# A change to a kernel

A Trainium2 kernel in raw Bass. Each change is traced through the code before it is run; then its result is given, and at the end why.

## The inputs

From the reference program:

~~~python
D_MODEL = 2048
BATCH = 1
SEQ = 256
DEPTH = 2
N_MIXERS = 4
EPS = 1e-6
SSM_D_INNER = 2 * D_MODEL
SSM_HEAD_DIM = 64
SSM_N_HEADS = SSM_D_INNER // SSM_HEAD_DIM
SSM_N_GROUPS = 8
SSM_HEADS_PER_GROUP = SSM_N_HEADS // SSM_N_GROUPS
SSM_D_STATE = 128
SSM_CONV = 4
SSM_CHUNK = 128
SSM_CONV_DIM = SSM_D_INNER + 2 * SSM_N_GROUPS * SSM_D_STATE
SSM_IN_DIM = SSM_D_INNER + SSM_CONV_DIM + SSM_N_HEADS
NSA_N_HEADS = 16
NSA_HEAD_DIM = D_MODEL // NSA_N_HEADS
NSA_KV_GROUPS = 4
NSA_HEADS_PER_GROUP = NSA_N_HEADS // NSA_KV_GROUPS
NSA_KV_DIM = NSA_KV_GROUPS * NSA_HEAD_DIM
NSA_CMP_STRIDE = 16
NSA_CMP_BLOCK = 2 * NSA_CMP_STRIDE
NSA_CMP_HIDDEN = 256
NSA_SEL_BLOCK = 64
NSA_TOP_N = 16
NSA_WINDOW = 512
NSA_Q_BLOCK = 32
NSA_IN_DIM = NSA_N_HEADS * NSA_HEAD_DIM + 6 * NSA_KV_DIM + 3 * NSA_N_HEADS
NSA_FORCE = 1e4
GDN_QK_HEADS = 16
GDN_V_HEADS = 32
GDN_HEAD_DIM = 128
GDN_KEY_DIM = GDN_QK_HEADS * GDN_HEAD_DIM
GDN_VAL_DIM = GDN_V_HEADS * GDN_HEAD_DIM
GDN_CONV = 4
~~~

The reference program's inputs, by name, type and shape:

~~~text
x: float32 [1, 256, 2048]
mix_norm: float32 [2, 2048]
ffn_norm: float32 [2, 2048]
ssm_w_in: float32 [1, 2048, 10304]
ssm_conv_w: float32 [1, 4, 6144]
ssm_conv_b: float32 [1, 6144]
ssm_dt_bias: float32 [1, 64]
ssm_a_log: float32 [1, 64]
ssm_d: float32 [1, 64]
ssm_norm: float32 [1, 4096]
ssm_w_out: float32 [1, 4096, 2048]
nsa_w_in: float32 [1, 2048, 5168]
nsa_q_norm: float32 [1, 128]
nsa_k_norm: float32 [1, 128]
nsa_cmp_pos: float32 [1, 32, 128]
nsa_cmp_k_w1: float32 [1, 4096, 256]
nsa_cmp_k_w2: float32 [1, 256, 128]
nsa_cmp_v_w1: float32 [1, 4096, 256]
nsa_cmp_v_w2: float32 [1, 256, 128]
nsa_w_out: float32 [1, 2048, 2048]
gdn_w_in: float32 [0, 2048, 12352]
gdn_conv_w: float32 [0, 4, 8192]
gdn_a_log: float32 [0, 32]
gdn_dt_bias: float32 [0, 32]
gdn_norm: float32 [0, 128]
gdn_w_out: float32 [0, 4096, 2048]
sgu_w_in: float32 [0, 2048, 8192]
sgu_norm: float32 [0, 4096]
sgu_w_s: float32 [0, 16, 128, 128]
sgu_b_s: float32 [0, 16, 128]
sgu_w_out: float32 [0, 4096, 2048]
ffn_w_gu: float32 [2, 2048, 11264]
ffn_conv_w: float32 [2, 3, 5632]
ffn_conv_b: float32 [2, 5632]
ffn_w_down: float32 [2, 5632, 2048]
~~~

## The kernel

This version passes the check below. Parts that the changes do not touch are left out, as marked.

~~~python
from contextlib import ExitStack
import numpy as np
import concourse.bass as bass
from concourse import mybir
P = 128
T = 256
L = 128
D_TILES = 2048 // P
RING = 4
UNIT = 8
EPS = 1e-6
GROUPS = 8
GH = 8
HD = 64
XT_G = 4
HEADS = GROUPS * GH
S_TILES = XT_G * GROUPS
FFN_TILES = 5632 // P
KVG = 4
HPG = 4
# ... lines 21 to 27 stand in the diff
F32R = mybir.dt.float32r
ACT = mybir.ActivationFunctionType
ALU = mybir.AluOpType
AX = mybir.AxisListType
UNITS_OF = {16: [8, 8], 32: [8, 8, 8, 8], 44: [8, 7, 7, 8, 7, 7]}
CONST = {}
# ... lines 34 to 41 left out
class Phase:
    def __init__(self, before, blocks, tiles, dram, first_tile=0, per_body=2, banks=None, together=1, first_banks=None):
        self.unit0 = before.unit0 + before.units if before else 0
        self.tile0 = before.tile0 + before.tiles if before else 0
        self.blocks, self.tiles, self.dram, self.first = blocks, tiles, dram, first_tile
        self.cuts = UNITS_OF[blocks]
        self.units = tiles * len(self.cuts)
        self.per_body = per_body
        self.body = per_body * len(self.cuts)
        self.n = tiles // per_body
        self.banks = banks or [(self.tile0 + k) % 2 for k in range(per_body)]
        self.bank_age = len(banks) if banks else 2
        self.first_banks = first_banks
        cuts = range(len(self.cuts))
        self.order = [(k, c) for k in range(per_body) for c in cuts]
        self.first_order = sorted(self.order, key=lambda u: (u[0] // together, u[1] == cuts[-1]) if together > 1 else u)
        assert self.n == 1 or (self.body % RING == 0 and per_body % 2 == 0)
        self.sizes = [self.cuts[c] for k, c in self.order]
    def plan(self, i):
# ... lines 61 to 78 stand in the diff
    with ctx:
        def sb(name, shape, dt=F32, on=None):
            return (on or ctx).enter_context(nc.sbuf_tensor(name, shape, dt))
        def sem(name):
            return ctx.enter_context(nc.semaphore(name))
        raw = sb("raw", [P, RING, UNIT * P])
        w_hi = sb("w_hi", [P, RING, UNIT * P], F32R)
        w_lo = sb("w_lo", [P, RING, UNIT * P], F32R)
        resid = sb("resid", [P, D_TILES, T])
        xn = sb("xn", [P, D_TILES, 2 * T], F32R)
        cst = sb("cst", [P, N_CONST])
        ones = sb("ones", [P, P])
        ident = sb("ident", [P, P])
        eps = sb("eps", [P, 2])
# ... lines 93 to 118 left out
        with ExitStack() as st:
            hid = sb("hid", [P, FFN_TILES, 2 * T], F32R, st)
            gpad = sb("gpad", [P, 2 + T], F32, st)
            gcv = sb("gcv", [P, T], F32, st)
            gact = sb("gact", [P, T], F32, st)
# ... lines 124 to 130 stand in the diff
            chid = sb("chid", [P, 4, KVG * NCMP], F32, st)
            w2 = sb("w2", [P, 4, P], F32, st)
            kvt = sb("kvt", [P, KVG, 4, P], F32, st)
            gate = sb("gate", [P, T], F32, st)
            gate_t = sb("gate_t", [P, 2, 48], F32, st)
            kcn = sb("kcn", [P, KVG * NCMP], F32, st)
            vcn = sb("vcn", [NCMP, KVG, P], F32, st)
# ... lines 138 to 144 left out
            mskc = sb("mskc", [P, 2, NCMP], F32, st)
            mx = sb("mx", [P, HPG, 6], F32, st)
            nm = sb("nm", [P, HPG, 6], F32, st)
            den = sb("den", [P, HPG, 6], F32, st)
            cf = sb("cf", [P, HPG, 6], F32, st)
            cin_f = [q[:, 8 * i:8 * i + 8].rearrange("p a t -> p (a t)")[:, 0:CMP_L * KVG * NCMP].rearrange(
# ... lines 151 to 156 stand in the diff
            krc = sb("krc", [P, KVG * NCMP], F32, st)
            q_st, qsq = q[:, 0:HPG], q[:, HPG:2 * HPG]
            prs = [pr2[:, 0], pr2[:, 1], q[:, 13:16].rearrange("p a t -> p (a t)").rearrange("p (b n) -> p b n", b=2)]
            pts = [pt[:], q[:, 9:13].rearrange("p (b a) t -> p b (a t)", b=2)]
            v_st = kv[:, 6:8].rearrange("p a t -> p (a t)")
        ps = [ctx.enter_context(nc.psum_tensor(f"ps{i}", [P, 2 * T], F32)) for i in range(8)]
        def bank(p, i, k):
            if p.first_banks and isinstance(i, int) and i == 0:
                return ps[p.first_banks[k]]
            return ps[p.banks[k % len(p.banks)]]
        cum_dram = nc.dram_tensor("cum_scratch", (HEADS, T), F32, kind="Internal").ap()
        raw_landed = [sem(f"raw_landed{i}") for i in range(RING)]
        unit_rounded = sem("unit_rounded")
        unit_split = sem("unit_split")
        unit_used = sem("unit_used")
        cross_copied = sem("cross_copied")
        tile_out = sem("tile_out")
        x_landed = [sem(f"x_landed{c}") for c in range(4)]
        consts_landed = sem("consts_landed")
        ones_set, ident_set, eps_set = sem("ones_set"), sem("ident_set"), sem("eps_set")
# ... lines 177 to 193 left out
        sq_half, sq_summed = sem("sq_half"), sem("sq_summed")
        gss_done, gstd_ready, grs_ready = sem("gss_done"), sem("gstd_ready"), sem("grs_ready")
        yn_ready, y_rounded, y_ready = sem("yn_ready"), sem("y_rounded"), sem("y_ready")
# ... lines 197 to 203 stand in the diff
        kqn_ready, vt_done, vt_ready = sem("kqn_ready"), sem("vt_done"), sem("vt_ready")
        gexp_ready, gsig_step, gt_done, gt_ready = sem("gexp_ready"), sem("gsig_step"), sem("gt_done"), sem("gt_ready")
        qsq_ready, qss_done, qstd_ready, rq_step = sem("qsq_ready"), sem("qss_done"), sem("qstd_ready"), sem("rq_step")
# ... lines 207 to 219 left out
        def bodies(eng, p, body):
            loop(eng, 0, p.n - 1, lambda i: body(i, (p.sizes * 3)[RING:]))
            end = p.unit0 + p.units - p.body + RING
            body(p.n - 1, [unit_sizes[w] if w < len(unit_sizes) else 0 for w in range(end, end + p.body)])
# ... lines 224 to 228 left out
        def norm_weight(n, m):
            at = CONST["ffn_norm" if n % 2 else "mix_norm"] + n // 2 * D_TILES
            return cst[:, bass.ds(m + at, 1)]
        def is_body(i, n):
            return isinstance(i, int) and i == n
# ... lines 234 to 242 left out
        def _(sp):
            def load(p):
                def body(i):
                    for v in range(p.body):
                        w = p.unit0 + v + i * p.body
# ... lines 248 to 253 stand in the diff
                        sp.dma_start(raw[:, slot, 0:n * P], p.dram[m, :, c0 * P:(c0 + n) * P]).then_inc(raw_landed[slot], 16)
                loop(sp, 0, p.n, body)
            for c in range(4):
                sp.dma_start(resid[:, 4 * c:4 * c + 4], x_in[:, 4 * c:4 * c + 4]).then_inc(x_landed[c], 16)
            for name in order:
                load(ph[name])
            p = ph["down1"]
            def store(m):
                sp.wait_ge(tile_out, p.tile0 + 1 + m)
                sp.dma_start(out[:, m], resid[:, m]).then_inc(out_stored, 16)
            loop(sp, 0, D_TILES, store)
            sp.wait_ge(out_stored, 16 * D_TILES)
        @block.scalar
        def _(act):
            act.dma_start(cst[:], consts_in).then_inc(consts_landed, 16)
            act.dma_start(hc[:], head_in).then_inc(consts_landed, 16)
            def round_unit(c, n, i=0, step=0):
                if not n:
                    return
                w, slot = c + i * step, c % RING
                act.wait_ge(raw_landed[slot], (c // RING + 1) * 16 + i * (step * 16 // RING))
                if c >= RING:
                    act.wait_ge(unit_used, w - RING + 1)
                act.activation(w_hi[:, slot, 0:n * P], raw[:, slot, 0:n * P], ACT.Copy).then_inc(unit_rounded, 1)
            def take_cross(p, i, k, n=T):
                t = p.tile0 + k + i * p.per_body
                end = next(v for v, ended in p.ends(i).items() if ended == k)
                act.wait_ge(unit_used, p.unit0 + end + 1 + i * p.body)
                if p.bank_age > 2 or p.first_banks:
                    act.wait_ge(tile_out, t - 1)
                act.activation(cross[:, (p.tile0 + k) % 2, 0:n], bank(p, i, k)[:, n:2 * n], ACT.Copy).then_inc(cross_copied, 1)
# ... lines 285 to 411 left out
            def ffn(l, p_gu, p_down):
                def body(j, nxt):
                    jj = j + l * FFN_TILES
                    gate_at = 2 if is_body(j, 0) else 1
                    for v in range(4):
# ... lines 417 to 421 left out
                        if v == gate_at + 1:
                            act.wait_ge(tile_out, p_gu.tile0 + 1 + 2 * j)
                            act.wait_ge(gate_act, jj)
                            act.activation(gcv[:], gpad[:, 2:2 + T], ACT.Identity,
                                           scale=cst[:, bass.ds(j * 3 + (CONST["ffn_conv_w"] + 3 * l * FFN_TILES + 2), 1)],
                                           bias=cst[:, bass.ds(j + (CONST["ffn_conv_b"] + l * FFN_TILES), 1)]).then_inc(gconv_begun, 1)
                        if v == 3:
                            act.wait_ge(gtap, jj * 2 + 2)
                            act.wait_ge(h_formed, jj)
                            act.activation(gact[:], gcv[:], ACT.Silu).then_inc(gate_act, 1)
                        if v == 3:
                            take_cross(p_gu, j, 1)
                            act.wait_ge(h_formed, jj + 1)
                            act.activation(hid[:, bass.ds(j, 1), 0:T], up[:].rearrange("p (o t) -> p o t", o=1), ACT.Copy).then_inc(hid_rounded, 1)
# ... lines 436 to 439 left out
            def plain_tiles(p, body_extra=None):
# ... lines 441 to 447 left out
                bodies(act, p, body)
            act.dma_start(w2[:], w_cmp2).then_inc(w2_landed, 16)
            plain_tiles(ph["kvc"])
            plain_tiles(ph["gates"])
            act.wait_ge(tile_out, ph["gates"].tile0 + 1)
            act.activation(gate[:], gate[:], ACT.Exp, scale=-1.0).then_inc(gexp_ready, 1)
            def cin_round(i):
# ... lines 455 to 492 stand in the diff
                for b in range(3):
                    for c in range(2):
                        rows = prc[:, u, c, 0:NCMP] if b == 0 else prs[u][:, b - 1, 0:L] if c == 0 else prs[u][:, b - 1, L:3 * L]
                        last = act.activation(rows, rows, ACT.Exp, scale=rq[:, c, h:h + 1],
                                              bias=nm[:, h, 2 * b + c:2 * b + c + 1], accum_out=den[:, h, 2 * b + c:2 * b + c + 1])
                last.then_inc(exp_done, 1)
            def pt0_copy(G, h):
                act.wait_ge(turned_p, G * HPG + (h + 1))
                act.activation(pts[h % 2][:, 0, 0:3 * L], ps[6][:, 0:3 * L], ACT.Copy)
                act.activation(pts[h % 2][0:NCMP, 0, 3 * L:4 * L], ps[6][0:NCMP, 3 * L:4 * L], ACT.Copy).then_inc(pt0_ready, 1)
            def o_round(G, h):
                act.wait_ge(o_done, G * HPG + (h + 1))
                act.activation(o_nsa[:, bass.ds(G * HPG + h, 1), 0:T], ps[4 + h % 2][:, 0:T].rearrange("p (o t) -> p o t", o=1),
                               ACT.Copy).then_inc(o_rounded, 1)
            def attend(G, v):
                if v == 0:
                    act.wait_ge(qss_done, G + 1)
                    act.wait_ge(exp_done, HPG * G)
                    act.activation(rq[:], ps[6][:, 0:2 * HPG].rearrange("p (c h) -> p c h", c=2), ACT.Sqrt,
                                   bias=eps[:, 1:2]).then_inc(qstd_ready, 1)
# ... lines 513 to 520 left out
            def q_body(g):
                p = ph["q"]
                for v in range(p.body):
                    round_unit(p.unit0 + RING + v, UNIT, g, p.body)
                    if v % 2:
# ... lines 526 to 535 stand in the diff
            q_bodies(act, q_body, attend)
            out_tiles(ph["nsa_out"], 3)
            ffn(1, ph["gu1"], ph["down1"])
        @block.tensor
        def _(pe):
            def gemm_unit(p, i, v, x, n=T):
                k, cut = p.plan(i)[v]
                k0, slot = sum(p.cuts[:cut]), (p.unit0 + v) % RING
                t = p.tile0 + k
                acc = bank(p, i, k)
                before = p.bank_age
                if p.first_banks and is_body(i, 1):
                    pe.wait_ge(tile_out, p.tile0)
                elif cut == 0 and not (p.first_banks and is_body(i, 0)) and (not isinstance(i, int) or t + i * p.per_body >= before):
                    pe.wait_ge(tile_out, t - before + 1 + i * p.per_body)
                slots = [(k0 + b, slice(b * P, (b + 1) * P)) for b in range(p.sizes[v])]
                pe.wait_ge(unit_split, p.unit0 + v + 1 + i * p.body)
                for at in range(0, len(slots), 2):
                    pair = slots[at:at + 2]
                    for kb, cols in pair:
                        pe.matmul(acc[:, 0:2 * n], w_hi[:, slot, cols], x[:, kb, 0:2 * n], start=(kb == 0), stop=False)
# ... lines 557 to 579 stand in the diff
            def gemm_first(n, p):
                second = [c for k, c in p.plan(0)].index(1)
                for v in range(p.body):
# ... lines 583 to 589 left out
            def gemm(p, x, first=0, n=T):
                def body(i):
                    for v in range(p.body):
                        gemm_unit(p, i, v, x, n)
                loop(pe, first, p.n, body)
            pe.wait_ge(ones_set, 1)
            for c in range(4):
                pe.wait_ge(xsq_ready, c + 1)
                for m in range(4):
                    mm = pe.matmul(ps[2][:, 0:T], ones[:], xsq[c][:, m * T:(m + 1) * T], start=(c + m == 0), stop=(c + m == 6))
            mm.then_inc(ssum_done, 1)
            gemm_first(0, ph["dt"])
            pe.wait_ge(ident_set, 1)
            def turn_dt():
                pe.wait_ge(ncum_ready, 1)
                pe.wait_ge(wend_ready, 1)
                for a, src in enumerate((wcum[0:HEADS, 4, 0], wcum[0:HEADS, 4, 1], wcum[0:HEADS, 6, 0], wcum[0:HEADS, 6, 1],
                                         wcum[0:HEADS, 7, 0])):
                    mm = pe.transpose(ps[3][:, a * HEADS:(a + 1) * HEADS], src, ident[0:HEADS, 0:HEADS])
# ... lines 609 to 663 left out
            def ffn(l, p_gu, p_down):
                gemm_first(1 + 2 * l, p_gu)
                gemm(p_gu, xn, first=1)
                for v in range(p_down.body):
# ... lines 668 to 670 left out
                    gemm_unit(p_down, 0, v, hid)
                gemm(p_down, hid, first=1)
            ffn(0, ph["gu0"], ph["down0"])
# ... lines 674 to 704 stand in the diff
                for g in range(KVG):
                    for m in range(2):
                        mm = pe.matmul(ps[7][0:NCMP, g * P:(g + 1) * P], chid[:, 2 + m, g * NCMP:(g + 1) * NCMP], w2[:, 2 + m],
                                       start=(m == 0), stop=(m == 1))
                mm.then_inc(vcmp_done, 1)
            def turn_gates():
                pe.wait_ge(gsig_step, 2)
                pe.wait_ge(vcmp_out, 1)
                for c in range(2):
                    mm = pe.transpose(ps[7][:, c * 48:(c + 1) * 48], gate[0:48, c * L:(c + 1) * L], ident[0:48, 0:48])
                mm.then_inc(gt_done, 1)
            kvf = kv[:].rearrange("p a t -> p (a t)")
            def query_sums(G):
                pe.wait_ge(qsq_ready, HPG * (G + 1))
                pe.wait_ge(pt0_ready, HPG * G)
                for h in range(HPG):
                    for c in range(2):
                        a = c * HPG + h
                        mm = pe.matmul(ps[6][:, a:a + 1], qsq[:, h, c * L:(c + 1) * L], ones[:, 0:1], start=True, stop=True)
                mm.then_inc(qss_done, 1)
            def scores(G, h):
                pe.wait_ge(masked, G * HPG + h)
                pe.wait_ge(tile_out, ph["q"].tile0 + HPG + G * HPG)
# ... lines 728 to 746 left out
            def outputs(G, h):
                o, pth = ps[4 + h % 2], pts[h % 2]
                pe.wait_ge(staged, G + 1)
                pe.wait_ge(pt0_ready, G * HPG + (h + 1))
                pe.wait_ge(pt1_ready, G * HPG + (h + 1))
                if not isinstance(G, int) or G * HPG + h >= 2:
                    pe.wait_ge(o_ready, G * HPG + (h - 1))
# ... lines 754 to 756 left out
                for c in range(2):
                    mm = pe.matmul(o[:, c * L:(c + 1) * L], vcs[:], pth[0:NCMP, c, 3 * L:4 * L], start=False, stop=(c == 1))
                mm.then_inc(o_done, 1)
# ... lines 760 to 768 left out
            def q_body(g):
                if is_body(g, 1):
                    pe.wait_ge(k_ready, 5)
                for v in range(ph["q"].body):
                    gemm_unit(ph["q"], g, v, xn)
# ... lines 774 to 784 stand in the diff
                if v < 2:
                    pe.wait_ge(o_ready, UNIT)
                    gemm_unit(ph["nsa_out"], 0, v, o_nsa)
            q_bodies(pe, q_body, last_attend)
            pe.wait_ge(o_ready, D_TILES)
            for v in range(2, ph["nsa_out"].body):
# ... lines 791 to 794 left out
        def _(dve):
            TT, TS, STT = dve.tensor_tensor, dve.tensor_scalar, dve.scalar_tensor_tensor
            def split_unit(c, n, i=0, step=0):
                if not n:
                    return
                w, slot = c + i * step, c % RING
                dve.wait_ge(unit_rounded, w + 1)
                TT(w_lo[:, slot, 0:n * P], raw[:, slot, 0:n * P], w_hi[:, slot, 0:n * P].bitcast(F32), ALU.subtract).then_inc(unit_split, 1)
            def tile_sum(p, i, k, dst, n=T):
                dve.wait_ge(cross_copied, p.tile0 + k + 1 + i * p.per_body)
                summed = TT(dst, bank(p, i, k)[:, 0:n], cross[:, (p.tile0 + k) % 2, 0:n], ALU.add)
                if p.tile0 in SCALED:
                    summed.then_inc(raw_sum, 1)
                    dve.wait_ge(raw_sum, SCALED[p.tile0] + k + 1 + i * p.per_body)
                    TT(dst, dst, rstd[:] if len(dst.shape) == 2 else rstd[:].unsqueeze(1), ALU.mult).then_inc(tile_out, 1)
                else:
                    summed.then_inc(tile_out, 1)
# ... lines 812 to 988 left out
            def ffn(l, p_gu, p_down):
                dve.memset(gpad[:, 0:2], 0.0).then_inc(gpad_set, 1)
                dve.wait_ge(gpad_set, l + 1)
                def body(j, nxt):
                    jj = j + l * FFN_TILES
                    gate_at = 2 if is_body(j, 0) else 1
                    for v in range(4):
# ... lines 996 to 1008 left out
                        if v == 3:
                            dve.wait_ge(hid_ready, jj)
                            tile_sum(p_gu, j, 1, up[:])
                            dve.wait_ge(tile_out, p_gu.tile0 + 2 + j * 2)
# ... lines 1013 to 1021 left out
            def plain_tiles(p, dst):
                def body(i, nxt):
                    for v in range(p.body):
# ... lines 1025 to 1027 left out
                        if v in p.ends(i):
                            tile_sum(p, i, p.ends(i)[v], dst(i * p.per_body + p.ends(i)[v]))
                bodies(dve, p, body)
            plain_tiles(ph["kvc"], lambda m: kv[:, bass.ds(m, 1)].rearrange("p o t -> p (o t)"))
            plain_tiles(ph["gates"], lambda m: gate[:])
            TT(kqn[:], col("k_norm"), col("q_norm"), ALU.mult).then_inc(kqn_ready, 1)
            dve.wait_ge(gexp_ready, 1)
# ... lines 1035 to 1042 stand in the diff
                    a = CONST["pos"] + 16 * half
                    last = TT(cin_f[i][:, 16 * half:16 * half + 16, g],
                              kv[:, 4 * i + g].rearrange("p (n l) -> p l n", l=16)[:, :, half:half + NCMP],
                              cst[:, a:a + 16].unsqueeze(2).broadcast_to([P, 16, NCMP]), ALU.add)
                if g == KVG - 1:
                    last.then_inc(cin_formed, 1)
            def cin_rest(i):
                n = KVG * NCMP
# ... lines 1051 to 1082 stand in the diff
                dve.wait_ge(turned_p, G * HPG + h // 3)
                TT(prc[:, u, :, 0:NCMP], ps[2][:, 3 * L:3 * L + 2 * NCMP].rearrange("p (c n) -> p c n", c=2), mskc[:], ALU.add).then_inc(cmp_masked, 1)
                for b in range(2):
                    for c, cut in enumerate((slice(0, L), slice(L, 3 * L))):
                        last = dve.tensor_tensor_reduce(prs[u][:, b, cut], ps[2 + b][:, cut], msk[:, cut], 1.0, NEG,
                                                        ALU.add, ALU.max, mx[:, h, 2 * b + 2 + c:2 * b + 3 + c])
                last.then_inc(masked, 1)
                dve.wait_ge(cmp_masked, G * HPG + (h + 1))
                dve.tensor_reduce(mx[:, h, 0:2], prc[:, u], AX.X, ALU.max).then_inc(cmp_max, 1)
                dve.wait_ge(cmp_max, G * HPG + (h + 1))
                dve.wait_ge(masked, G * HPG + (h + 1))
                if h == 0:
                    dve.wait_ge(qstd_ready, G + 1)
                    dve.reciprocal(rq[:], rq[:]).then_inc(rq_step, 1)
# ... lines 1097 to 1099 left out
            def normalise(G, h):
# ... lines 1101 to 1105 left out
                dve.reciprocal(den[:, h], den[:, h]).then_inc(den_step, 1)
# ... lines 1107 to 1121 left out
            def o_rest(G, h):
                dve.wait_ge(o_rounded, G * HPG + (h + 1))
# ... lines 1124 to 1136 left out
            def q_body(g):
                p = ph["q"]
                for v in range(p.body):
                    split_unit(p.unit0 + RING + v, UNIT, g, p.body)
                    if v % 2:
                        if is_body(g, 0):
                            dve.wait_ge(kbc_done, 4)
                        else:
                            dve.wait_ge(scores_done, (g - 1) * HPG + (v // 2 + 1))
# ... lines 1146 to 1165 stand in the diff
                        dve.wait_ge(floor_set, 1)
            q_bodies(dve, q_body, attend)
            out_tiles(ph["nsa_out"], 3)
            ffn(1, ph["gu1"], ph["down1"])
        @block.gpsimd
        def _(pool):
            pool.memset(ones[:], 1.0).then_inc(ones_set, 1)
            pool.memset(ident[:], 0.0).then_inc(ident_zero, 1)
            pool.wait_ge(ident_zero, 1)
            pool.affine_select(out=ident[:], in_=ident[:], compare_op=ALU.not_equal, fill=1.0, base=0, pattern=[[-1, P]],
                               channel_multiplier=1).then_inc(ident_set, 1)
            def stream_squares(n, p):
                def ready(m):
                    pool.wait_ge(tile_out, p.tile0 + 1 + m)
# ... lines 1180 to 1198 left out
            def scan(g):
                pool.wait_ge(y_done, g)
                pool.dma_start(wcum[:].rearrange("p h c l -> p h (c l)"), cum_dram[bass.ds(g * GH, GH), :].partition_broadcast(P)).then_inc(cum_landed, 16)
                pool.dma_start(cex[:], cum_dram[bass.ds(g * GH, GH), L:T].partition_broadcast(P)).then_inc(cum_landed, 16)
# ... lines 1203 to 1209 left out
                def mask(c):
                    return pool.affine_select(out=wcum[:, :, c], in_=wcum[:, :, c], compare_op=ALU.is_ge, fill=NEG, base=0,
                                              pattern=[[0, GH], [1, L]], channel_multiplier=-1)
# ... lines 1213 to 1222 left out
            pool.wait_ge(mask_zero, 2)
            for a in (0, 2 * L):
                pool.affine_select(out=msk[:, a:a + L], in_=msk[:, a:a + L], compare_op=ALU.is_ge, fill=NEG, base=0,
# ... lines 1226 to 1231 stand in the diff
            pool.wait_ge(kbc_done, 4)
            def stage(G):
                pool.wait_ge(o_done, G * HPG)
                pool.tensor_copy(v_st, kvt[:, bass.ds(G, 1)].rearrange("p o a d -> p (o a d)"))
                pool.tensor_copy(vcs[:], vcn[:, bass.ds(G, 1)].rearrange("p o d -> p (o d)")).then_inc(staged, 1)
            def query_squares(g):
                for h in range(HPG):
                    pool.wait_ge(tile_out, ph["q"].tile0 + (h + 1) + g * HPG)
# ... lines 1240 to 1243 left out
            pool.wait_ge(vt_ready, 4)
# ... lines 1245 to 1251 left out
def blocks_of(w, order=None):
    k, m = w.shape[0] // P, w.shape[1] // P
    b = w.reshape(k, P, m, P).transpose(2, 1, 0, 3).reshape(m, P, k * P)
    return np.ascontiguousarray(b if order is None else b[order])
# ... lines 1256 to 1259 left out
def kernel(**inputs):
# ... lines 1261 to 1264 left out
    inner, state = S_TILES * P, GROUPS * P
# ... lines 1266 to 1268 left out
    for g in range(GROUPS):
        xs = slice(x_at + g * XT_G * P, x_at + (g + 1) * XT_G * P)
# ... lines 1271 to 1286 left out
    arrays = {
        "x_in": a["x"][0].reshape(T, D_TILES, P).transpose(2, 1, 0),
        "consts_in": consts,
        "head_in": np.stack([a["ssm_dt_bias"][0], a["ssm_a_log"][0]], axis=1),
        "w_ssm_in": ssm_in,
        "w_ssm_out": blocks_of(a["ssm_w_out"][0]),
        "w_gu0": blocks_of(a["ffn_w_gu"][0], gate_up),
        "w_gu1": blocks_of(a["ffn_w_gu"][1], gate_up),
        "w_down0": blocks_of(a["ffn_w_down"][0]),
        "w_down1": blocks_of(a["ffn_w_down"][1]),
        "w_nsa_in": nsa_in,
        "w_cmp": np.concatenate([blocks_of(a["nsa_cmp_k_w1"][0]), blocks_of(a["nsa_cmp_v_w1"][0])], axis=0),
        "w_cmp2": np.stack([a[n][0][m * P:(m + 1) * P] for n in ("nsa_cmp_k_w2", "nsa_cmp_v_w2") for m in range(2)], axis=1),
        "w_nsa_out": blocks_of(a["nsa_w_out"][0]),
    }
    arrays = {k: np.ascontiguousarray(v) for k, v in arrays.items()}
    assert arrays["consts_in"].shape == (P, N_CONST)
    nc = bacc.Bacc("TRN2", target_bir_lowering=False, num_devices=1)
# ... lines 1305 to 1310 left out
~~~

## The check

Each version is built for the chip and then run in the instruction-level simulator with its race detector on. The run must end, and the outputs must be finite and agree with the reference within bounds. A version can fail by a data race, a semaphore race, a deadlock, NaN or inf, wrong values, a read of memory that it has not written, or a refusal by the build. The simulator fills memory that was never written with NaN and refuses most reads of bytes that still belong to an earlier tile. The race detector takes semaphore waits and drains, with what follows from them, as order. Queue order serves between TensorE's matmuls and transposes, except in the row-tile case below; on another engine it does not order a compute instruction's write after an earlier compute instruction's read, whatever the distance. It also counts as data races, when nothing orders them, two engines on one PSUM bank and 32-partition quadrant, reads included; two matmuls from different row tiles of one tiling mode into one bank and quadrant; and two Pool instructions in which different Q7 cores both read or both write the same 16 partitions, the cores being counted from each operand's start partition. A wait on an engine's compute instruction covers its earlier compute instructions. Most reads of SBUF or PSUM bytes last written under another tensor's name are refused, padding included.

## Change 1, to the kernel above

~~~diff
--- before.py
+++ after.py
@@ -21,7 +21,9 @@
 NCMP = T // 16 - 1
 CMP_L = 32
 CMP_N = 2 * KVG * NCMP
-CMP_PAD = T - CMP_N
+KVS_ORDER = [0, 1, 2, 3, 8, 9, 10, 11, 4, 5, 6, 7, 12, 13, 14, 15]
+CMP_GAPS = [3, 4, 5, 5, 6, 7, 8, 8, 9, 10, 11, 11, 12, 13, 14, 14]
+FOLD_BANK = [2, 6]
 NEG = -1e30
 FLOOR = -1e20
 F32 = mybir.dt.float32
@@ -61,18 +63,44 @@
         return self.first_order if isinstance(i, int) and i == 0 else self.order
     def ends(self, i):
         return {v: k for v, (k, c) in enumerate(self.plan(i)) if c == len(self.cuts) - 1}
+class Woven(Phase):
+    def __init__(self, before, blocks, tiles, dram, tile_order, gaps, inner):
+        super().__init__(before, blocks, tiles, dram, 0, tiles)
+        self.tile_order, self.inner = tile_order, inner
+        self.order, at = [], 0
+        for k in range(tiles):
+            self.order += [(k, 0), (k, 1)]
+            for _ in range(gaps.count(k)):
+                self.order.append((None, at))
+                at += 1
+        self.first_order = self.order
+        self.units = self.body = len(self.order)
+        self.sizes = [UNIT] * self.units
+        self.inner_at = {u: v for v, (k, u) in enumerate(self.order) if k is None}
+    def ends(self, i):
+        return {v: k for v, (k, c) in enumerate(self.order) if k is not None and c == 1}
+    def source(self, v):
+        k, c = self.order[v]
+        n = UNIT * P
+        if k is None:
+            part = slice(c % 8 * n // 2, (c % 8 + 1) * n // 2)
+            return self.inner[c // 8 * 2:c // 8 * 2 + 2, :, part].rearrange("m p n -> p m n")
+        return self.dram[self.tile_order[k], :, c * n:(c + 1) * n]
 def trunk(nc, x_in, consts_in, head_in, w_ssm_in, w_ssm_out, w_gu0, w_gu1, w_down0, w_down1, w_nsa_in,
           w_cmp, w_cmp2, w_nsa_out, out):
     ph = {}
     last = None
-    for name, blocks, tiles, dram, first, per, *more in (
+    for name, blocks, tiles, dram, *more in (
             ("dt", 16, 1, w_ssm_in, 0, 1), ("ssm", 16, 80, w_ssm_in, 1, 10, [1, 5, 6, 7, 0]),
             ("ssm_out", 32, 16, w_ssm_out, 0, 4, [1, 5, 6, 7], 4),
             ("gu0", 16, 88, w_gu0, 0, 2, None, 2, [3, 4]), ("down0", 44, 16, w_down0, 0, 2),
-            ("kvc", 16, 8, w_nsa_in, 1, 2, None, 2, [3, 4]), ("gates", 16, 1, w_nsa_in, 0, 1), ("kvs", 16, 16, w_nsa_in, 9, 2),
-            ("cmp", 32, 4, w_cmp, 0, 4), ("q", 16, 16, w_nsa_in, 25, HPG), ("nsa_out", 16, 16, w_nsa_out, 0, 4, [0, 1, 2, 3], 2),
+            ("kvc", 16, 8, w_nsa_in, 1, 2, None, 2, [3, 4]), ("gates", 16, 1, w_nsa_in, 0, 1), ("kvs", 16, 16, w_nsa_in),
+            ("q", 16, 16, w_nsa_in, 25, HPG), ("nsa_out", 16, 16, w_nsa_out, 0, 4, [0, 1, 2, 3], 2),
             ("gu1", 16, 88, w_gu1, 0, 2, None, 2, [5, 6]), ("down1", 44, 16, w_down1, 0, 2)):
-        last = ph[name] = Phase(last, blocks, tiles, dram, first, per, *more)
+        if name == "kvs":
+            last = ph[name] = Woven(last, blocks, tiles, dram, [9 + m for m in KVS_ORDER], CMP_GAPS, w_cmp)
+        else:
+            last = ph[name] = Phase(last, blocks, tiles, dram, *more)
     order = list(ph)
     unit_sizes = [n for name in order for n in ph[name].sizes * ph[name].n]
     ctx = ExitStack()
@@ -124,7 +152,7 @@
             up = sb("up", [P, T], F32, st)
         with ExitStack() as st:
             with ExitStack() as st2:
-                cin = [sb(f"cin{i}", [P, CMP_L * CMP_N + CMP_PAD], F32R, st2) for i in range(2)]
+                cin = [sb(f"cin{i}", [P, CMP_L * CMP_N], F32R, st2) for i in range(2)]
             o_nsa = sb("o_nsa", [P, D_TILES, 2 * T], F32R, st)
             kv = sb("kv", [P, 24, T], F32, st)
             q = sb("q", [P, D_TILES, T], F32, st)
@@ -151,6 +179,8 @@
                 "p (l g n) -> p l g n", l=CMP_L, g=KVG) for i in range(2)]
             ksq = [q[:, 2 * n:2 * n + 2].rearrange("p a t -> p (a t)") for n in range(4)]
             kcsq = q[:, 8, 0:KVG * NCMP]
+            halves = [q[0:CMP_N, 9 + i] for i in range(2)]
+            fold = sb("fold", [P, KVG * NCMP], F32, st)
             krs = sb("krs", [P, 4 * KVG], F32, st)
             kdiag = q[:, 0:8].rearrange("p a t -> p (a t)").rearrange("p (n k) -> p n k", k=L)
             keys = [kv[:, a:a + 2].rearrange("p a t -> p (a t)") for a in (8, 10, 16, 18)]
@@ -197,7 +227,8 @@
         gpad_set, gconv_begun, gtap, gate_act = sem("gpad_set"), sem("gconv_begun"), sem("gtap"), sem("gate_act")
         h_formed, hid_rounded, hid_ready = sem("h_formed"), sem("hid_rounded"), sem("hid_ready")
         w2_landed, cin_formed, cin_rounded, cin_ready = sem("w2_landed"), sem("cin_formed"), sem("cin_rounded"), sem("cin_ready")
-        chid_ready = sem("chid_ready")
+        chid_ready, cmp_copied, cmp_folded = sem("chid_ready"), sem("cmp_copied"), sem("cmp_folded")
+        fold_zero, fold_half, fold_set = sem("fold_zero"), sem("fold_half"), sem("fold_set")
         kcmp_done, vcmp_done, kcmp_out, vcmp_out = sem("kcmp_done"), sem("vcmp_done"), sem("kcmp_out"), sem("vcmp_out")
         kdiag_ready, kbc_done = sem("kdiag_ready"), sem("kbc_done")
         ksq_ready, kss_done, kstd_ready, krs_ready, k_ready = sem("ksq_ready"), sem("kss_done"), sem("kstd_ready"), sem("krs_ready"), sem("k_ready")
@@ -248,6 +279,10 @@
                         slot = (p.unit0 + v) % RING
                         if not isinstance(w, int) or w >= RING:
                             sp.wait_ge(unit_split, w - RING + 1)
+                        if p is ph["kvs"]:
+                            dst = raw[:, slot] if p.order[v][0] is not None else raw[:, slot].rearrange("p (m n) -> p m n", m=2)
+                            sp.dma_start(dst, p.source(v)).then_inc(raw_landed[slot], 16)
+                            continue
                         k, c = p.plan(i)[v]
                         m = i * p.per_body + (k + p.first)
                         c0, n = sum(p.cuts[:c]), p.sizes[v]
@@ -455,38 +490,40 @@
                 act.wait_ge(cin_formed, i + 1)
                 act.activation(cin[i][:, 0:CMP_L * CMP_N].rearrange("p (l n) -> p l n", l=CMP_L)[:, :, 0:KVG * NCMP],
                                cin_f[i].rearrange("p l g n -> p l (g n)"), ACT.Copy).then_inc(cin_rounded, 1)
+            def key_square(n):
+                act.wait_ge(cin_ready, 2)
+                act.wait_ge(tile_out, ph["kvs"].tile0 + 2 * n + 2)
+                act.activation(ksq[n], keys[n], ACT.Square).then_inc(ksq_ready, 1)
+            def key_std():
+                act.wait_ge(kss_done, 1)
+                act.activation(krs[:], ps[6][:, 0:4 * KVG], ACT.Sqrt, scale=1.0 / P, bias=eps[:, 0:1]).then_inc(kstd_ready, 1)
+            def cmp_copy(i):
+                act.wait_ge(unit_used, p.unit0 + p.inner_at[8 * i + 7] + 1)
+                act.wait_ge(cin_ready, 2)
+                act.activation(halves[i], ps[7][0:CMP_N, 0:T], ACT.Copy).then_inc(cmp_copied, 1)
+            def cmp_silu(i):
+                act.wait_ge(cmp_folded, i + 1)
+                act.activation(chid[:, 2 * i:2 * i + 2], ps[FOLD_BANK[i]][:, 0:CMP_N].rearrange("p (f n) -> p f n", f=2),
+                               ACT.Silu).then_inc(chid_ready, 1)
+            def values_turned(g):
+                act.wait_ge(vt_done, g + 1)
+                act.activation(kvt[:, g].rearrange("p a d -> p (a d)"), ps[2 + g][:], ACT.Copy).then_inc(vt_ready, 1)
             p = ph["kvs"]
-            def kvs_body(i, nxt):
-                for v in range(4):
-                    round_unit(p.unit0 + RING + v, nxt[v], i, 4)
-                    if v % 2:
-                        take_cross(p, i, v // 2)
-                    if is_body(i, 0) and v == 3:
-                        cin_round(0)
-                    if is_body(i, p.n - 1) and v == 0:
-                        cin_round(1)
-            bodies(act, p, kvs_body)
-            p = ph["cmp"]
-            end = p.unit0 + RING
+            steps = {4: lambda: key_square(0), 5: lambda: key_square(1), 8: lambda: key_square(2), 9: lambda: key_square(3),
+                     10: lambda: cmp_silu(0), 11: key_std}
             for v in range(p.body):
-                round_unit(end + v, unit_sizes[end + v])
-                if v % 4 == 3:
-                    k = v // 4
-                    take_cross(p, 0, k, KVG * NCMP)
-                    act.wait_ge(tile_out, p.tile0 + k + 1)
-                    act.activation(chid[:, k], chid[:, k], ACT.Silu).then_inc(chid_ready, 1)
-                if v <= 3:
-                    n = v
-                    act.wait_ge(cin_ready, 2)
-                    act.wait_ge(tile_out, ph["kvs"].tile0 + 16)
-                    act.activation(ksq[n], keys[n], ACT.Square).then_inc(ksq_ready, 1)
-                if 5 <= v <= 8:
-                    g = v - 5
-                    act.wait_ge(vt_done, g + 1)
-                    act.activation(kvt[:, g].rearrange("p a d -> p (a d)"), ps[2 + g][:], ACT.Copy).then_inc(vt_ready, 1)
-                if v == 6:
-                    act.wait_ge(kss_done, 1)
-                    act.activation(krs[:], ps[6][:, 0:4 * KVG], ACT.Sqrt, scale=1.0 / P, bias=eps[:, 0:1]).then_inc(kstd_ready, 1)
+                round_unit(p.unit0 + RING + v, UNIT)
+                if v == 3:
+                    cin_round(0)
+                if v == 5:
+                    cin_round(1)
+                if v in p.ends(0):
+                    take_cross(p, 0, p.ends(0)[v])
+                    if p.ends(0)[v] in steps:
+                        steps[p.ends(0)[v]]()
+                for i in range(2):
+                    if v == p.inner_at[8 * i + 7]:
+                        cmp_copy(i)
             def exps(G, h):
                 u = h % 3
                 act.wait_ge(nm_ready, G * HPG + (h + 1))
@@ -526,10 +563,17 @@
                         take_cross(p, g, v // 2)
                     if not is_body(g, 0):
                         attend(g - 1, v)
+                    elif v == 0:
+                        cmp_silu(1)
+                        values_turned(0)
                     elif v == 1:
+                        values_turned(1)
+                        values_turned(2)
+                    elif v == 2:
+                        values_turned(3)
                         act.wait_ge(kcmp_done, 1)
                         act.activation(kcsq, ps[6][:, 0:KVG * NCMP], ACT.Square).then_inc(ksq_ready, 1)
-                    elif v == 3:
+                    elif v == 4:
                         act.wait_ge(kss_done, 2)
                         act.activation(krc[:], ps[6][:, P:P + KVG * NCMP], ACT.Sqrt, scale=1.0 / P,
                                        bias=eps[:, 0:1]).then_inc(kstd_ready, 1)
@@ -557,23 +601,29 @@
                     for kb, cols in pair:
                         mm = pe.matmul(acc[:, n:2 * n], w_lo[:, slot, cols], x[:, kb, 0:n], start=False, stop=(kb == p.blocks - 1))
                 mm.then_inc(unit_used, 1)
-            def cmp_unit(p, v):
-                k, x, slot, acc = v // 4, cin[v // 8], (p.unit0 + v) % RING, bank(p, 0, v // 4)
-                if v % 4 == 0:
-                    pe.wait_ge(tile_out, p.tile0 + k - 1)
+            def cmp_unit(p, v, u):
+                i, slot = u // 8, (p.unit0 + v) % RING
+                if u % 8 == 0:
+                    pe.wait_ge(cin_ready, i + 1)
+                    pe.wait_ge(cmp_copied, i)
                 pe.wait_ge(unit_split, p.unit0 + v + 1)
-                n = KVG * NCMP
-                for b in range(UNIT):
-                    kb = (v % 4) * UNIT + b
-                    hi, lo = w_hi[:, slot, b * P:(b + 1) * P], w_lo[:, slot, b * P:(b + 1) * P]
-                    xs = x[:, kb * CMP_N:kb * CMP_N + T]
-                    wide = T if kb else T + n
-                    if kb:
-                        pe.matmul(acc[:, n:n + T], lo, xs, start=False, stop=False)
-                    mm = pe.matmul(acc[:, 0:wide], hi, x[:, kb * CMP_N:kb * CMP_N + wide], start=(kb == 0), stop=(kb == p.blocks - 1))
-                    if kb == 0:
-                        mm = pe.matmul(acc[:, n:n + T], lo, xs, start=False, stop=False)
+                acc = ps[7][0:CMP_N, 0:T].rearrange("p (m n) -> p m n", m=2)
+                for b in range(4):
+                    l = u % 8 * 4 + b
+                    rows = cin[i][:, l * CMP_N:(l + 1) * CMP_N]
+                    hi, lo = (w[:, slot].rearrange("p (m n) -> p m n", m=2)[:, :, b * P:(b + 1) * P] for w in (w_hi, w_lo))
+                    pe.matmul(acc, rows, hi, start=(l == 0), stop=False)
+                    mm = pe.matmul(acc, rows, lo, start=False, stop=(l == CMP_L - 1))
                 mm.then_inc(unit_used, 1)
+            def cmp_fold(i):
+                pe.wait_ge(fold_set, 1)
+                pe.wait_ge(cmp_copied, i + 1)
+                if i:
+                    pe.wait_ge(kstd_ready, 1)
+                for f in range(2):
+                    mm = pe.matmul(ps[FOLD_BANK[i]][:, f * KVG * NCMP:(f + 1) * KVG * NCMP], halves[i][:, f * P:(f + 1) * P],
+                                   fold[0:CMP_N], start=True, stop=True)
+                mm.then_inc(cmp_folded, 1)
             def stream_norm(n):
                 pe.wait_ge(ssq_step, D_TILES * n)
                 pe.matmul(ps[2][:, 0:T], ones[:], ssq[:], start=True, stop=True).then_inc(ssum_done, 1)
@@ -674,31 +724,37 @@
             gemm_first(2, ph["kvc"])
             gemm(ph["kvc"], xn, first=1)
             gemm(ph["gates"], xn)
-            gemm(ph["kvs"], xn)
-            for v in range(ph["cmp"].body):
-                if v % 8 == 0:
-                    pe.wait_ge(cin_ready, v // 8 + 1)
-                cmp_unit(ph["cmp"], v)
-                if 2 <= v <= 5:
-                    g = v - 2
-                    pe.wait_ge(tile_out, ph["kvs"].tile0 + 16)
-                    for a in range(4):
-                        tile = (12, 20)[a // 2] + g
-                        mm = pe.transpose(ps[2 + g][:, a * P:(a + 1) * P], kv[:, tile, (a % 2) * L:(a % 2 + 1) * L], ident[:])
-                    mm.then_inc(vt_done, 1)
-                if v == 5:
-                    pe.wait_ge(ksq_ready, 4)
-                    for a in range(4 * KVG):
-                        mm = pe.matmul(ps[6][:, a:a + 1], ksq[a // 4][:, (a % 4) * L:(a % 4 + 1) * L], ones[:, 0:1], start=True, stop=True)
-                    mm.then_inc(kss_done, 1)
-                if 12 <= v <= 15:
-                    n = v - 12
-                    pe.wait_ge(kdiag_ready, 1)
-                    pe.wait_ge(vt_ready, n + 1)
+            def key_sums():
+                pe.wait_ge(ksq_ready, 4)
+                for a in range(4 * KVG):
+                    mm = pe.matmul(ps[6][:, a:a + 1], ksq[a // 4][:, (a % 4) * L:(a % 4 + 1) * L], ones[:, 0:1], start=True, stop=True)
+                mm.then_inc(kss_done, 1)
+            def key_scales():
+                pe.wait_ge(kdiag_ready, 1)
+                pe.wait_ge(chid_ready, 1)
+                for n in range(4):
                     pe.matmul(ps[2 + n][:], ones[:], kdiag[:, 4 * n:4 * n + 4], start=True, stop=True).then_inc(kbc_done, 1)
+            def turn_values(g):
+                pe.wait_ge(tile_out, ph["kvs"].tile0 + 12 + g + 1)
+                pe.wait_ge(k_ready, g + 1)
+                for a in range(4):
+                    tile = (12, 20)[a // 2] + g
+                    mm = pe.transpose(ps[2 + g][:, a * P:(a + 1) * P], kv[:, tile, (a % 2) * L:(a % 2 + 1) * L], ident[:])
+                mm.then_inc(vt_done, 1)
+            p = ph["kvs"]
+            steps = {9: lambda: cmp_fold(0), 10: key_sums, 13: key_scales}
+            for v in range(p.body):
+                if p.order[v][0] is None:
+                    cmp_unit(p, v, p.order[v][1])
+                else:
+                    gemm_unit(p, 0, v, xn)
+                if v in p.ends(0) and p.ends(0)[v] in steps:
+                    steps[p.ends(0)[v]]()
+            cmp_fold(1)
+            turn_values(0)
             def compressed():
                 pe.wait_ge(w2_landed, 16)
-                pe.wait_ge(chid_ready, 4)
+                pe.wait_ge(chid_ready, 2)
                 for m in range(2):
                     mm = pe.matmul(ps[6][:, 0:KVG * NCMP], w2[:, m], chid[:, m], start=(m == 0), stop=(m == 1))
                 mm.then_inc(kcmp_done, 1)
@@ -774,11 +830,15 @@
                     if not is_body(g, 0):
                         attend(g - 1, v)
                     elif v == 0:
+                        turn_values(1)
+                        turn_values(2)
+                    elif v == 1:
+                        turn_values(3)
                         compressed()
-                    elif v == 2:
+                    elif v == 3:
                         pe.wait_ge(ksq_ready, 5)
                         pe.matmul(ps[6][:, P:P + KVG * NCMP], ones[:], kcsq, start=True, stop=True).then_inc(kss_done, 1)
-                    elif v == 3:
+                    elif v == 4:
                         turn_gates()
             def last_attend(G, v):
                 attend(G, v)
@@ -1035,8 +1095,6 @@
             TS(gate[:], gate[:], 1.0, None, ALU.add).then_inc(gsig_step, 1)
             dve.wait_ge(gsig_step, 1)
             dve.reciprocal(gate[:], gate[:]).then_inc(gsig_step, 1)
-            for i in range(2):
-                dve.memset(cin[i][:, CMP_L * CMP_N:].bitcast(F32), 0.0)
             def cin_form(i, g):
                 dve.wait_ge(tile_out, ph["kvc"].tile0 + 8)
                 for half in range(2):
@@ -1051,32 +1109,29 @@
                 both = cin[i][:, 0:CMP_L * CMP_N].rearrange("p (l n) -> p l n", l=CMP_L)
                 dve.wait_ge(cin_rounded, i + 1)
                 TT(both[:, :, n:2 * n], cin_f[i].rearrange("p l g n -> p l (g n)"), both[:, :, 0:n].bitcast(F32), ALU.subtract).then_inc(cin_ready, 1)
-            p = ph["kvs"]
-            def kvs_body(i, nxt):
-                for v in range(4):
-                    split_unit(p.unit0 + RING + v, nxt[v], i, 4)
-                    if v % 2:
-                        tile_sum(p, i, v // 2, kv[:, bass.ds(i * 2 + (8 + v // 2), 1)].rearrange("p o t -> p (o t)"))
-                    if is_body(i, 0):
-                        cin_form(v // 2, 2 * (v % 2))
-                        cin_form(v // 2, 2 * (v % 2) + 1)
-                    if is_body(i, p.n - 1) and v in (1, 2):
-                        cin_rest(v - 1)
-            bodies(dve, p, kvs_body)
             def norm_keys(n):
                 dve.wait_ge(kqn_ready, 1)
                 dve.wait_ge(kbc_done, n + 1)
                 STT(keys[n], keys[n], kqn[:], ps[2 + n][:], ALU.mult, ALU.mult).then_inc(k_ready, 1)
-            p = ph["cmp"]
+            def key_roots():
+                dve.wait_ge(kstd_ready, 1)
+                dve.reciprocal(krs[:], krs[:]).then_inc(krs_ready, 1)
+            p = ph["kvs"]
             for v in range(p.body):
-                split_unit(p.unit0 + RING + v, unit_sizes[p.unit0 + RING + v])
-                if v % 4 == 3:
-                    tile_sum(p, 0, v // 4, chid[:, v // 4], KVG * NCMP)
-                if v == 7:
-                    dve.wait_ge(kstd_ready, 1)
-                    dve.reciprocal(krs[:], krs[:]).then_inc(krs_ready, 1)
-                if v >= 13:
-                    norm_keys(v - 13)
+                split_unit(p.unit0 + RING + v, UNIT)
+                if v in p.ends(0):
+                    k = p.ends(0)[v]
+                    tile_sum(p, 0, k, kv[:, 8 + KVS_ORDER[k]])
+                    if k == 11:
+                        key_roots()
+                    if k in (13, 14):
+                        norm_keys(2 * k - 26)
+                        norm_keys(2 * k - 25)
+                if v < 4:
+                    cin_form(v // 2, 2 * (v % 2))
+                    cin_form(v // 2, 2 * (v % 2) + 1)
+                if v in (4, 6):
+                    cin_rest(v // 2 - 2)
             def mask(G, h):
                 u = h % 3
                 dve.wait_ge(scores_done, G * HPG + (h + 1))
@@ -1146,20 +1201,17 @@
                         tile_sum(p, g, v // 2, q_st[:, v // 2])
                     if not is_body(g, 0):
                         attend(g - 1, v)
-                    elif v == 0:
-                        norm_keys(3)
-                    elif v == 2:
+                    elif v == 3:
                         dve.wait_ge(vcmp_done, 1)
                         dve.tensor_copy(vcn[:].rearrange("p g d -> p (g d)"), ps[7][0:NCMP, :]).then_inc(vcmp_out, 1)
-                    elif v == 4:
+                    elif v == 5:
                         dve.wait_ge(kstd_ready, 2)
                         dve.reciprocal(krc[:], krc[:]).then_inc(krs_ready, 1)
                         dve.wait_ge(krs_ready, 2)
                         STT(kcn[:], ps[6][:, 0:KVG * NCMP], kqn[:], krc[:], ALU.mult, ALU.mult).then_inc(k_ready, 1)
-                    elif v == 5:
+                    elif v == 6:
                         dve.wait_ge(gt_done, 1)
                         dve.tensor_copy(gate_t[:].rearrange("p c h -> p (c h)"), ps[7][:, 0:96]).then_inc(gt_ready, 1)
-                    elif v == 6:
                         dve.wait_ge(mask_ready, 1)
                         dve.wait_ge(gt_ready, 1)
                         dve.memset(prc[:], FLOOR).then_inc(floor_set, 1)
@@ -1226,6 +1278,13 @@
                                    pattern=[[-1, L]], channel_multiplier=1)
             pool.affine_select(out=mskc[:], in_=mskc[:], compare_op=ALU.is_ge, fill=NEG, base=-(CMP_L - 1),
                                pattern=[[L, 2], [-16, NCMP]], channel_multiplier=1).then_inc(mask_ready, 1)
+            pool.memset(fold[:], 0.0).then_inc(fold_zero, 1)
+            pool.wait_ge(fold_zero, 1)
+            pool.affine_select(out=fold[:], in_=fold[:], compare_op=ALU.not_equal, fill=1.0, base=0, pattern=[[-1, KVG * NCMP]],
+                               channel_multiplier=1).then_inc(fold_half, 1)
+            pool.wait_ge(fold_half, 1)
+            pool.affine_select(out=fold[:], in_=fold[:], compare_op=ALU.not_equal, fill=1.0, base=-KVG * NCMP, pattern=[[-1, KVG * NCMP]],
+                               channel_multiplier=1).then_inc(fold_set, 1)
             pool.wait_ge(krs_ready, 1)
             pool.tensor_tensor(kdiag, ident[:].unsqueeze(1).broadcast_to([P, 4 * KVG, L]),
                                krs[:].unsqueeze(2).broadcast_to([P, 4 * KVG, L]), ALU.mult).then_inc(kdiag_ready, 1)
~~~

### Trace

**1. Hunks in order.**
- `CMP_PAD` goes; `KVS_ORDER`, `CMP_GAPS`, `FOLD_BANK = [2, 6]` come.
- `Woven`: 32 kvs units plus 16 compression units; phase "cmp" goes.
- `cin` loses its padding.
- New `halves` (q rows 9, 10; 120 partitions) and `fold`.
- Five new semaphores.
- SP: loads from `p.source(v)`.
- ACT: kvs loop with `key_square`, `key_std`, `cmp_copy` (ps7), `cmp_silu` (ps2, ps6).
- ACT q body 0: `cmp_silu(1)`, `values_turned`, later steps shifted.
- PE: `cmp_unit` with `cin` stationary into ps7; `cmp_fold`.
- PE: `key_sums`, `key_scales`, `turn_values`; `compressed` waits `chid_ready` 2.
- PE q body 0: turns, steps shifted.
- DVE: padding memset removed.
- DVE: kvs loop rewritten.
- DVE q body 0: steps shifted.
- Pool builds `fold`.

**2. Unit order.** Tile k ends at v: 0→1, 1→3, 2→5, 3→7, 4→10, 5→13, 6→17, 7→20, 8→23, 9→27, 10→30, 11→33, 12→37, 13→40, 14→43, 15→47. Inner units: u0=8, u7=25, u8=28, u15=45. The total is 48, equal to the old 32+16, so later ring slots are unchanged. Later `tile0` values fall by 4, which keeps bank and `cross` parity. The definition of `SCALED` is left out.

**3. Ring.** At step v, ACT's `round_unit` waits `unit_used ≥ unit0+v+1`, which is PE's unit v. That unit needs the split made at DVE step v−4. Inner units increment `unit_used` once each, so `take_cross` at `unit0+end+1` names the right unit. Each load moves 1024 floats per partition; for inner units [P,2,512] meets [P,2,512].

**4. Are the compression values right?** u=0 loads blocks 0–3 of matrices 0,1; u=7 blocks 28–31; u=8 blocks 0–3 of matrices 2,3. `l = u % 8 * 4 + b` matches `part`. The output is 120 partitions × 256 fp32, inside one bank. `start=(l == 0)` falls on the first `hi` matmul, which covers both halves. Rows 0–59 hold cin_hi·(hi+lo), rows 60–119 cin_lo·(hi+lo). `fold` has ones at p=j and at p=j+60, so `halves[i][:, f*P:(f+1)*P]` transposed times `fold[0:120]` gives [128,60] with both halves added. That is the layout of `chid[:, 2i+f]`. The two `start=True` matmuls share a bank but accumulate nothing; the Trainium skill, "PSUM — Partial Sum Buffer", states that the first-matmul flag clears bits and leaves data. The first result survives.

**5. Is anything read unwritten?** `cmp_unit` reads `cin` columns up to 32·120, all written by `cin_round` and `cin_rest`; the removed memset served only the wide reads that are gone, and it carried no wait. `cmp_copy` writes the 120 partitions of `halves` that the fold reads. `cmp_silu` reads 128 × 120 words, all written by the fold. `fold` is set under its own name, with `fold_zero`, `fold_half`, `fold_set` between steps. The Pool waits ahead of the mask work, which order this memset against earlier owners of the bytes, are left out.

**6. cin timing.** DVE gives `cin_formed` 1 at v=1 and 2 at v=3. ACT rounds at v=3 and v=5. DVE `cin_rest` runs at v=4 and v=6. PE first needs `cin_ready` 1 at v=8 and 2 at v=28. Every wait points backwards.

**7. Aliases in q.** `ksq` (rows 0–7) overlays `cin_f[0]`, and `halves` overlays `cin_f[1]`. Both writers hold `act.wait_ge(cin_ready, 2)`, which follows `cin_rounded` 2 and so covers ACT's own reads too. `kdiag` overwrites `ksq` after `krs_ready` ← `kstd_ready` ← `kss_done`, past PE's reads. `q_st` is guarded by `kbc_done` 4. `pts[1][:, 0]` (rows 9–10) is written by `pt0_copy` after `turned_p`, a PE count later than `cmp_fold(1)`.

**8. Keys.** k=0..3 write kv 8..11 and k=4..7 write kv 16..19. `key_square(n)` waits `tile0+2n+2`: n=0 needs tiles 0,1; n=2 needs 4,5 (count 6); n=3 needs 6,7 (count 8). They run at v=10, 13, 23, 27. `key_sums` at v=30 needs `ksq_ready` 4, given at ACT v=27. `key_std` and `key_roots` follow at v=33, then Pool's `kdiag`, then `key_scales` at v=40. DVE `norm_keys` 0,1 run at v=40 and 2,3 at v=43, each on `kbc_done` n+1. The in-place key write lies behind ACT's squares through that same chain. No cycle forms.

**9. Bank ps7.** `cmp_copy(0)` at v=25 waits `unit0+26`. Does u8 overwrite it early? `pe.wait_ge(cmp_copied, i)` with i=1 holds it. `cmp_copy(1)` waits `unit0+46`. `compressed` writes ps7 after `cmp_fold(1)`, which waited `cmp_copied` 2. `turn_gates` keeps `vcmp_out`.

**10. Banks ps2–ps5.** `cmp_fold(0)` at v=27 waits `cmp_copied` 1. `cmp_silu(0)` reads ps2 at v=30, and `key_scales` holds `chid_ready` 1 before rewriting it. `turn_values(g)` writes ps[2+g] after `k_ready` g+1, the DVE read of that bank. Its sources are kv 12+g (k=8+g) and 20+g (k=12+g), covered by `tile0+13+g`; g=3 needs 16, given at DVE v=47. `scores` later waits q's `tile_out` +4, which follows `cross_copied` from ACT v=7, and the check counts that wait as covering ACT's earlier `values_turned`.

**11. Bank ps6.** Sequence: `key_sums` write; `key_std` read; `cmp_fold(1)` behind `kstd_ready` 1; `cmp_silu(1)` behind `cmp_folded` 2; `compressed` behind `chid_ready` 2; Square behind `kcmp_done`; PE sum behind `ksq_ready` 5; Sqrt behind `kss_done` 2; DVE behind `kstd_ready` 2; body 1 behind `k_ready` 5. `chid_ready` totals 2 and `k_ready` 4+1=5, so each link is met exactly.

**12. q body 0, deadlock?** ACT v=0 needs `cmp_folded` 2 and `vt_done` 1, both issued by PE before q unit 0. ACT v=1 needs `vt_done` 2,3 from PE v=0. ACT v=2 needs `vt_done` 4 and `kcmp_done` from PE v=1, which needs only ACT v=0. PE v=3 needs the Square of ACT v=2. PE v=4 needs the DVE v=3 copy, whose split needs PE unit 3. DVE v=5 needs ACT v=4; DVE v=6 needs PE v=4. Each wait resolves on an earlier step of the other engine. `vt_ready` still reaches 4 for Pool.

**13. Operands and space.** Both `cmp_unit` operands are F32R from partition 0, with 120 stationary columns and 256 moving; both fold operands are F32 with 120 rows from partition 0. Whether a 120-column float32r stationary has a further limit, the Trainium skill does not say; it fits the 128×128 array. Two `cin` take 30720 B, under `o_nsa`'s 32768 B, so `kv` is not overlaid. `fold` adds 240 B. Each new semaphore has a single incrementing engine.

**14. Weighing.** No fault follows from the printed lines. The riskiest new accesses are `cmp_fold(1)` into ps6, closed by `pe.wait_ge(kstd_ready, 1)`, and the `halves` write over `cin_f[1]`, closed by `act.wait_ge(cin_ready, 2)`. The remaining doubt lies in the builder's handling of the new matmul shapes and in the omitted Pool waits. The forecast is a pass.

Verdict before the run: it passes the check (chance of passing: 77 in 100).

### Result

The version passed the check. It also gave the right result on a Trainium2 chip.

## Why change 1 passed

A near version failed with a data race:

~~~text
PsumBankConflict: PSUM bank conflict (core 0): Activation READ(ps6) and the earlier PE WRITE(ps6) both use PSUM bank 6, partitions 0-31, and nothing orders them: the earlier instruction is PE instruction #8883 and engine Activation is only synchronized with PE instructions through #8873.
Prior Instruction I-7944 :  PE Matmult out=[dt.float32@ps6_set+9:[[512, 128], [1, 1]]] in=[dt.float32@ones_set:[[128, 128], [1, 1]], dt.float32@q_set+1152:[[4096, 128], [1, 128]]] start_tensor_calc=True stop_tensor_calc=True tile_size=(128, 128) tile_position=(0, 0) 
[cut]
~~~

From that version to this one (the hunks that bear on the fault; 3 others are left out):

~~~diff
--- before.py
+++ after.py
@@ -24,5 +24,5 @@
 KVS_ORDER = [0, 1, 2, 3, 8, 9, 10, 11, 4, 5, 6, 7, 12, 13, 14, 15]
 CMP_GAPS = [3, 4, 5, 5, 6, 7, 8, 8, 9, 10, 11, 11, 12, 13, 14, 14]
-FOLD_AT = 64
+FOLD_BANK = [2, 6]
 NEG = -1e30
 FLOOR = -1e20
@@ -502,5 +504,5 @@
             def cmp_silu(i):
                 act.wait_ge(cmp_folded, i + 1)
-                act.activation(chid[:, 2 * i:2 * i + 2], ps[6][:, FOLD_AT:FOLD_AT + CMP_N].rearrange("p (f n) -> p f n", f=2),
+                act.activation(chid[:, 2 * i:2 * i + 2], ps[FOLD_BANK[i]][:, 0:CMP_N].rearrange("p (f n) -> p f n", f=2),
                                ACT.Silu).then_inc(chid_ready, 1)
             def values_turned(g):
@@ -606,17 +608,19 @@
                     pe.wait_ge(cmp_copied, i)
                 pe.wait_ge(unit_split, p.unit0 + v + 1)
-                acc = ps[7][0:CMP_N, 0:T]
+                acc = ps[7][0:CMP_N, 0:T].rearrange("p (m n) -> p m n", m=2)
                 for b in range(4):
                     l = u % 8 * 4 + b
-                    rows, cols = cin[i][:, l * CMP_N:(l + 1) * CMP_N], slice(b * T, (b + 1) * T)
-                    pe.matmul(acc, rows, w_hi[:, slot, cols], start=(l == 0), stop=False)
-                    mm = pe.matmul(acc, rows, w_lo[:, slot, cols], start=False, stop=(l == CMP_L - 1))
+                    rows = cin[i][:, l * CMP_N:(l + 1) * CMP_N]
+                    hi, lo = (w[:, slot].rearrange("p (m n) -> p m n", m=2)[:, :, b * P:(b + 1) * P] for w in (w_hi, w_lo))
+                    pe.matmul(acc, rows, hi, start=(l == 0), stop=False)
+                    mm = pe.matmul(acc, rows, lo, start=False, stop=(l == CMP_L - 1))
                 mm.then_inc(unit_used, 1)
             def cmp_fold(i):
                 pe.wait_ge(fold_set, 1)
                 pe.wait_ge(cmp_copied, i + 1)
-                pe.wait_ge(chid_ready, i)
+                if i:
+                    pe.wait_ge(kstd_ready, 1)
                 for f in range(2):
-                    mm = pe.matmul(ps[6][:, FOLD_AT + f * KVG * NCMP:FOLD_AT + (f + 1) * KVG * NCMP], halves[i][:, f * P:(f + 1) * P],
+                    mm = pe.matmul(ps[FOLD_BANK[i]][:, f * KVG * NCMP:(f + 1) * KVG * NCMP], halves[i][:, f * P:(f + 1) * P],
                                    fold[0:CMP_N], start=True, stop=True)
                 mm.then_inc(cmp_folded, 1)
@@ -728,4 +732,5 @@
             def key_scales():
                 pe.wait_ge(kdiag_ready, 1)
+                pe.wait_ge(chid_ready, 1)
                 for n in range(4):
                     pe.matmul(ps[2 + n][:], ones[:], kdiag[:, 4 * n:4 * n + 4], start=True, stop=True).then_inc(kbc_done, 1)
~~~

The tightest spot is tile 10 of the kvs loop (v=30), where PE runs `key_sums` into `ps[6][:, a:a + 1]` while ACT runs `cmp_silu(0)`. No wait orders these two: `cmp_silu` waits for `cmp_folded` 1, and the `take_cross` before it for `unit_used`, both raised before `key_sums`. `FOLD_BANK = [2, 6]` keeps them apart by placing the first fold in ps2.

The near version folded into ps6 at `FOLD_AT = 64`, columns 64–183, clear of columns 0–15. Disjoint columns do not help. The Trainium skill, "PSUM — Partial Sum Buffer", states that two engines on one bank and quadrant collide even at different addresses, and the message applies that rule.

The PE write named is `key_sums` at a=9: `ps6_set+9`, and `q_set+1152` = 4·256+128 is `ksq[2]` at column 128. The reader is likely `cmp_silu(0)`, since `key_std` waits for `kss_done`. #8883 lies ten after #8873, which fits a=0..9 following the unit that `take_cross` awaited.

The later reuses are ordered too: `pe.wait_ge(chid_ready, 1)` stands before `key_scales` rewrites ps2, and `pe.wait_ge(kstd_ready, 1)` before the second fold enters ps6. Under the check's rules both appear already implied by `kdiag_ready`, which follows `krs_ready` and `kstd_ready`; removing them is not run.

The trace in hindsight. Steps 10 and 11 decided it: they placed `cmp_silu(0)` in ps2 and chained every ps6 access by a wait. Step 12 is false at "PE v=1, which needs only ACT v=0": that step also waits for `k_ready` 4, `tile_out` at kvs `tile0`+16 and `w2_landed` 16, all raised earlier, so no cycle follows. Step 14 named `cmp_fold(1)` as one of the two riskiest accesses, though `kdiag_ready` already orders it; it did not name the unordered pair `key_sums` and `cmp_silu(0)`. Step 10 did not ask what orders `cmp_fold(0)` after earlier readers of ps2. Steps 2, 5 and 10 rested on left-out lines (`SCALED`, the Pool waits, the body of `scores`). The pass and the chip run settle those doubts and the 120-column float32r stationary.

To carry over. When a change weaves new PE and ACT steps into an existing loop, list per PSUM bank every access of each engine by loop step, and require a wait or a different bank or quadrant for each pair of accesses by two different engines. Disjoint columns of one bank and quadrant do not separate two engines.
